# A change to a kernel

A Trainium2 kernel in raw Bass. Each change is traced through the code before it is run; then its result is given, and at the end why.

## The inputs

From the reference program:

~~~python
D_MODEL = 1024
BATCH = 1
SEQ = 512
DEPTH = 2
GRID_W = 64
CTX_LEN = 256
HEAD_DIM = 64
BLOCK = 128
EPS = 1e-6
ROPE_THETA = 10000.0
NEG_INF = -1e30
A_HEADS = 4
A_KV_HEADS = 2
WINDOW = 128
B_HEADS = 4
B_Q_RANK = 192
B_KV_RANK = 128
B_NOPE = 64
B_ROPE = 32
B_V = 64
C_HEADS = 4
C_QK = 32
C_V = 64
D_HEADS = 4
D_KV_HEADS = 2
N_EXPERTS = 16
CAPACITY_FACTOR = 2
D_EXPERT = 1024
A_COLS = A_HEADS * HEAD_DIM + 2 * A_KV_HEADS * HEAD_DIM
B_COLS = B_Q_RANK + B_KV_RANK + B_ROPE
C_COLS = 4 * C_HEADS * C_QK + C_HEADS * C_V
D_COLS = D_HEADS * HEAD_DIM + 2 * D_KV_HEADS * HEAD_DIM
IN_COLS = A_COLS + B_COLS + C_COLS + D_COLS
COL_SPLITS = (A_COLS, A_COLS + B_COLS, A_COLS + B_COLS + C_COLS)
MIX_WIDTH = A_HEADS * HEAD_DIM + B_HEADS * B_V + C_HEADS * C_V + D_HEADS * HEAD_DIM
kernel_name = "hybrid_parallel_heads_diffusion_block"
_drawn_inputs = setup_inputs
def setup_inputs(seed: int = 0) -> dict:
    key = jax.random.key(seed)
    ks = jax.random.split(key, 24)
    D, L = D_MODEL, DEPTH
    def nrm(i, shape, s):
        return jax.random.normal(ks[i], shape, jnp.float32) * s
    def gain(i, shape):
        return 1.0 + nrm(i, shape, 0.02)
    return {
        "x": nrm(0, (BATCH, SEQ, D), 1.0),
        "c": nrm(1, (BATCH, D), 1.0),
        "ctx": nrm(2, (BATCH, CTX_LEN, D), 1.0),
        "c_ctx": nrm(3, (D,), 1.0),
        "w_mod": nrm(4, (L, D, 6 * D), 0.5 * D ** -0.5),
        "b_mod": nrm(5, (L, 6 * D), 0.02),
        "g_attn": gain(6, (L, D)),
        "g_ffn": gain(7, (L, D)),
        "w_in": nrm(8, (L, D, IN_COLS), D ** -0.5),
        "a_sink": nrm(9, (L, A_HEADS), 0.5),
        "b_q_norm": gain(10, (L, B_Q_RANK)),
        "b_w_uq": nrm(11, (L, B_Q_RANK, B_HEADS * (B_NOPE + B_ROPE)), B_Q_RANK ** -0.5),
        "b_kv_norm": gain(12, (L, B_KV_RANK)),
        "b_w_ukv": nrm(13, (L, B_KV_RANK, B_HEADS * (B_NOPE + B_V)), B_KV_RANK ** -0.5),
        "c_lambda": nrm(14, (L, 4, C_QK), 0.1),
        "c_subln": gain(15, (L, C_V)),
        "d_q_norm": gain(16, (L, HEAD_DIM)),
        "d_k_norm": gain(17, (L, HEAD_DIM)),
        "w_out": nrm(18, (L, MIX_WIDTH, D), MIX_WIDTH ** -0.5),
        "w_router": nrm(19, (L, D, N_EXPERTS), D ** -0.5),
        "w_gate": nrm(20, (L, N_EXPERTS, D, D_EXPERT), D ** -0.5),
        "w_up": nrm(21, (L, N_EXPERTS, D, D_EXPERT), D ** -0.5),
        "w_down": nrm(22, (L, N_EXPERTS, D_EXPERT, D), D_EXPERT ** -0.5),
        "g_final": gain(23, (D,)),
    }
def setup_inputs(seed=0):
    import zlib
    import numpy as np
    out = dict(_drawn_inputs(seed))
    spreads = {}
    factors = {'g_attn': 8.0,
     'g_ffn': 5.832,
     'a_sink': 8.0,
     'b_q_norm': 8.0,
     'b_w_uq': 2.691,
     'b_kv_norm': 8.0,
     'c_lambda': 2.997,
     'c_subln': 8.0,
     'd_q_norm': 8.0,
     'd_k_norm': 8.0,
     'g_final': 2.905}
    for name, (base, spread) in spreads.items():
        noise = np.random.default_rng([zlib.crc32(name.encode()), seed]).standard_normal(out[name].shape)
        drawn = base * np.exp(spread * noise) if base else spread * noise
        out[name] = __import__('jax').numpy.asarray(drawn.astype(out[name].dtype))
    for name, factor in factors.items():
        out[name] = (out[name] * factor).astype(out[name].dtype)
    return out
~~~

## The kernel

This version passes the check below. Parts that the changes do not touch are left out, as marked.

~~~python
import math
from contextlib import ExitStack
import concourse.bass as bass
import numpy as np
from concourse import mybir
f32 = mybir.dt.float32
f32r = mybir.dt.float32r
u32 = mybir.dt.uint32
ALU = mybir.AluOpType
ACT = mybir.ActivationFunctionType
AX = mybir.AxisListType
P = 128
D, L = 1024, 2
KD = D // P
CTX, LAT = 256, 512
TC, TL = CTX // P, LAT // P
TT = TC + TL
NTOK = CTX + LAT
# ... lines 19 to 32 left out
STEPS = [(sec, t) for sec in range(len(SECTIONS)) for t in range(TT)]
NSTEP = len(STEPS)
SLOTS = 20
SCALE = [HD ** -0.5] * 4 + [B_QK ** -0.5] * 4 + [C_QK ** -0.5] * 8 + [HD ** -0.5] * 4
KTILE = [0] * 4 + [1, 2, 3, 4] + [5] * 4 + [6] * 4 + [7] * 4
LAST_SLOT = [0, 1, 2, 3, 4, 5, 6, 7, 9, 11, 13, 15, 16, 17, 18, 19]
# ... lines 39 to 42 left out
HALF = 3 * P
def keys_of(t, slot):
    if t < TC:
        return list(range(TC))
    if slot < 4:
        b = t - TC
        return list(range(TC)) + [TC + j for j in range(max(b - 1, 0), min(b + 1, TL - 1) + 1)]
# ... lines 50 to 61 stand in the diff
    if 4 <= slot < 8:
# ... lines 63 to 73 stand in the diff
    ready = {i * SLOTS + s + LAG: i * TURNS + v for i in range(len(tiles)) for v, s in enumerate(LAST_SLOT)}
    plan, waiting = [], None
    for s in range(n + LAG + 2):
        v = ready.get(s)
        i, at = divmod(s, SLOTS)
        jobs = []
        if at in QT_AT and i + 1 < len(tiles):
            jobs.append(("Q", i + 1, QT_AT.index(at)))
        if i and s < n:
            if at in OT_AT:
                jobs.append(("T", i - 1, OT_AT.index(at)))
            if at in OP_AT:
                jobs.append(("O", i - 1, OP_AT.index(at)))
# ... lines 87 to 89 left out
        plan.append((s if s < n else None, v, mult, jobs, ready.get(s + 1)))
    return plan
def tail_steps(plan, early):
    steps = [n for n, entry in enumerate(plan) if entry[0] is None][1:]
    return {step: n for n, step in enumerate(steps[:early])}
def norm_steps(plan):
    at = {pv // TURNS: n for n, (_, _, pv, _, _) in enumerate(plan) if pv is not None and pv % TURNS == 11}
    at[max(at)] = 1 + max(n for n, entry in enumerate(plan) if entry[4] is not None)
# ... lines 98 to 103 left out
ACT_DONE = np.cumsum([uses_act(*s) for s in STEPS])
DVE_DONE = np.cumsum([uses_dve(*s) for s in STEPS])
def k_jobs(tau):
    out = []
    if 0 <= tau < NSTEP and SECTIONS[STEPS[tau][0]][0] in ("A", "C1", "D"):
        out.append(tau)
    if 0 <= tau - 2 < TT:
        out.append(tau - 2)
# ... lines 112 to 122 left out
TURN_AT = {(8, 1): (0,), (8, 2): (1,), (9, 0): (2,), (9, 1): (3,), (9, 2): (4,), (10, 0): (5,), (10, 1): (6,), (10, 2): (7,)}
# ... lines 124 to 129 left out
PAIRS = TT // 2
# ... lines 131 to 134 left out
    last = max(i for _, _, _, jobs, _ in plan for _, i, _ in jobs)
# ... lines 136 to 140 left out
def backbone_program(nc, A, out):
    ctx = ExitStack()
    with ctx:
        def sb(name, cols, dt=f32, rows=P):
            return ctx.enter_context(nc.sbuf_tensor(name, [rows, cols], dt))
        def sem(name):
            return ctx.enter_context(nc.semaphore(name))
        def view(tensor, p0, n, col, *dims):
            w = tensor.shape[1]
            return bass.AP(tensor, p0 * w + col, [[w, n], *[list(d) for d in dims]])
        X = sb("X", TT * D)
        ident = sb("ident", P)
# ... lines 153 to 186 left out
        ar = sb("arena", AR)
# ... lines 188 to 193 left out
        KN = PX + 2560
# ... lines 195 to 198 left out
        KT, VV, QN = 0, 6144, 10752
        QNW = 1152
        MS1, MS2 = QN + 640, 5 * NTOK
        QN_AT = {"A": 0, "B": 256, "C1": 640, "D": 896}
# ... lines 203 to 205 left out
        RING = (0, 6144, 8192, 10240, 12288, 14336, 2048, 4096, 16384, 18432, 20480, 22528, 24576)
        OPEN = {0: 1, 1: 2, 6: 3}
        SW = (384, 256)
        NSLOT = (11, 13)
# ... lines 210 to 230 left out
        def raw_turned(k, t):
            return (QT if k < 4 else KT) + k * NTOK + t * P
# ... lines 233 to 238 left out
        psS = [ctx.enter_context(nc.psum_tensor(f"psS{i}", [P, 1024], f32)) for i in range(2)]
# ... lines 240 to 242 left out
        BANKS = [(psS[0], 0), (psS[0], 512), (psS[1], 0), (psS[1], 512), (psT, 0), (psT, 512), (psO, 0), (psM, 0)]
        def bank(b, p0=0, n=P, col=0, w=512):
            t, c = BANKS[b]
            return t[p0:p0 + n, c + col:c + col + w]
        def bankv(b, p0, n, col, *dims):
            t, c = BANKS[b]
            return view(t, p0, n, c + col, *dims)
# ... lines 250 to 267 left out
        Z = [sems(l, "sq xn ht htev htevd win0 win1 proj pact pdve dsq bsq bt btev bs bsa bsd kn kpe kt "
                     "S nb P mixed T PTa PTd O Og mj me y he gp ge cp ce xg") for l in range(L)]
        once = {n: sem(n) for n in "open want gd gt gtev rbp rb fg fgev yh yl wb wo lgev pe_ex prb at dup dupT ffn_done xready fxn_sq fxn xr lp st xt xtd lgp lgpc xp done silu prod hp Cn bn qs".split()}
# ... lines 271 to 276 left out
        def slot_filled(l, j):
            j += FIRST[l]
            i = j % NSLOT[l]
            earlier = MOD_FILLS[i] + sum(i < NSLOT[k] and (FIRST[k] + NLOAD - 1 - i) // NSLOT[k] + 1 for k in range(l))
            return s_w[i], 16 * (earlier + j // NSLOT[l] + 1)
        def late_bank(g):
            return 7 - (g - MOD_FRONT)
# ... lines 284 to 290 stand in the diff
        PLANS = [attention_plan(list(range(TT))), attention_plan(list(range(TC, TT)))]
        TILES = [list(range(TT)), list(range(TC, TT))]
        NCONST = 4 + 4 * L
        rows = nc.dram_tensor("normed_rows", (NTOK, D), f32).ap()
        FP = [places(l) for l in range(L)]
        stl_r, yh_r, yl_r = (nc.alloc_sbuf_tensor_at(name, [P, cols], f32r, offset=arena_at + 4 * FP[0][at])
                             for name, cols, at in (("selection_r", 2 * LAT + CTX, "STL"), ("output_high", 3 * D, "YH"),
# ... lines 298 to 300 left out
        def _(sp):
            def load(dst, src, s, columns=False):
                sp.dma_start(dst, src, allow_slow_non_contiguous=columns).then_inc(s, 16)
            def mod_chunk(n):
# ... lines 305 to 314 left out
                else:
                    sp.wait_ge(s_mused, KD) if i == 1 else sp.wait_ge(Z[0]["ht"], 2 * TT)
# ... lines 317 to 339 left out
            for l in range(L):
# ... lines 341 to 348 left out
                for sec, (_, c0, _, nc_) in enumerate(SECTIONS):
                    while l == 0 and mod_next[0] < len(MOD_CHUNKS) - MOD_LATE:
                        n = mod_next[0]
                        if sec < 2 or (n - MOD_SLOTS >= KD and MOD_STEP[n - MOD_SLOTS][0] >= (sec - 1) * TT):
# ... lines 353 to 355 left out
                    if sec >= 2:
                        sp.wait_ge(z["proj"], (sec - 1) * TT)
# ... lines 358 to 375 left out
                for j in range(FIRST[l] + NLOAD):
# ... lines 377 to 381 left out
                    elif last >= 0:
                        st, e = divmod(last - FIRST[l], QUAD)
                        sp.wait_ge(z["done"], groups_done(l, 0, st, 2 if l == 0 else e // 2))
                    if j < FIRST[l]:
                        _, r, k = MOD_CHUNKS[MOD_FRONT * KD + j]
                        slot = RING[j % NSLOT[l]]
                        load(ar[:, slot:slot + SLOT], A["w_mod"][L - 1, k * P:(k + 1) * P, r * 2048:(r + 1) * 2048], s_w[j % NSLOT[l]])
# ... lines 389 to 391 left out
                    w, kq, slot = A[("w_gate", "w_up", "w_down")[st // 4]], st % 4, RING[j % NSLOT[l]]
                    load(ar[:, slot:slot + SLOT].rearrange("p (k n) -> p k n", k=2),
# ... lines 394 to 403 left out
        def _(pool):
            nc.gpsimd.memset(modrow[:, :], 0.0).then_inc(s_bm0, 1)
            done = 0
            def powers(n):
                nonlocal done
                base = done
                with pool.Fori(0, n) as i:
                    pool.wait_ge(s_pin, i + (base + 1))
                    nc.gpsimd.tensor_tensor(pw[:, 8:16], pw[:, 0:8], pw[:, 16:24], ALU.pow).then_inc(s_pout, 1)
                done += n
            for l in range(L):
# ... lines 415 to 427 stand in the diff
                        exchanged(i + 1)
                    powers(1)
                powers(2)
                nx, F = SW[l] // P, FP[l]
                pool.wait_ge(s_xd, 16 * (l * TT + len(TILES[l])))
                for q in range(NQ):
# ... lines 434 to 439 left out
                    for i in range(nx):
# ... lines 441 to 443 left out
                        nc.gpsimd.indirect_dma_start(
                            out=ar[:, F["XG"] + i * D:F["XG"] + (i + 1) * D], out_offset=None, in_=rows,
                            in_offset=bass.IndirectOffsetOnAxis(ap=LIU[:, c:c + 1], axis=0),
                            bounds_check=NTOK - 1).then_inc(z["xg"] if q else s_g[i], 16)
            powers(1)
        @block.tensor
        def _(pe):
            def mm(o, lhsT, rhs, start=True, stop=True):
                return nc.tensor.matmul(o, lhsT, rhs, start=start, stop=stop)
            def tr(o, in_, n=P):
# ... lines 454 to 463 stand in the diff
                tr(bank(0, col=80 + 8 * k, w=L * KD // 2), view(ar, 0, L * KD // 2, GF + k, (2, P)), L * KD // 2)
            tr(bank(0, 0, 96, 64, 2 * L), vecq, 2 * L).then_inc(s_vt, 1)
            pe.wait_ge(s_scm, 1)
            def mod_mult(n):
                pe.wait_ge(s_w[n % 8], 16 * (n // 8 + 1))
                k = n % 8
                if k == 0 and n:
                    pe.wait_ge(s_mcol, n // 8)
                for j in range(4):
# ... lines 473 to 478 left out
                    last = mm(bank(2, 32 * j, 32), scm[:, k * 32:(k + 1) * 32], rhs, k == 0, k == 7)
                last.then_inc(s_mused, 1)
            def mod_transpose(g, b=2):
                pe.wait_ge(s_mrow, g + 1)
                for t in range(4):
# ... lines 484 to 487 left out
                    last = tr(bank(b, col=t * P, w=P), row)
                last.then_inc(s_mT, 1)
            def late_mod(n):
# ... lines 491 to 493 left out
                if k == 0:
                    mm(bank(b), ident[:, :], modrow[:, g * 512:(g + 1) * 512], True, False)
                for c in range(4):
                    a = RING[j % NSLOT[0]] + c * 512
                    last = mm(bank(b, 32 * c, 32), scm[:, k * 32:(k + 1) * 32], ar[:, a:a + 512], False, k == KD - 1)
# ... lines 499 to 501 left out
            for l in range(L):
                z = Z[l]
                def gates(sec, sent, banks, which=range(4)):
                    for n in which:
                        s, jj = n // 2, n % 2
                        j = 2 * (sec % 2) + jj
                        mm(bank(banks[n]), view(ident, 0, P, 32 * j + s, (0, P)),
                           modrow[:, l * 1536 + sec // 2 * 512:l * 1536 + sec // 2 * 512 + 512]).then_inc(z[sent], 1)
                def turned(t):
                    pe.wait_ge(z["xn"], t + 1)
                    for g in range(2):
                        if t >= 2:
                            pe.wait_ge(z["htev" if g == 0 else "htevd"], t - 1)
                        for c in range(4):
                            a = XN + t * D + (4 * g + c) * P
                            last = tr(bank(4 + 2 * (t % 2) + g, col=c * P, w=P), ar[:, a:a + P])
# ... lines 518 to 525 left out
                def job(kind, i, r):
# ... lines 527 to 534 left out
                    if kind == "Q":
                        a = qn + QN_AT[("A", "B", "D", "C1")[r]]
                        if r == 1:
                            for h in range(4):
                                last = tr(bank(b, 0, 96, h * P, P), ar[:, a + 96 * h:a + 96 * h + 96])
                        else:
                            for c in range(2):
                                last = tr(bank(b, col=c * P, w=P), ar[:, a + c * P:a + c * P + P])
                    elif kind == "T":
                        pe.wait_ge(z["Cn"], l * TT + i + 1)
                        for c in range(2):
                            a = OS + c * P
                            last = tr(bank(b, col=c * P, w=P), ar[:, a:a + P])
                    else:
# ... lines 549 to 551 left out
                        for k in range(KD):
                            a = WOUT + k * D + r * 512
                            last = mm(bank(b), ar[:, qn + k * P:qn + (k + 1) * P], ar[:, a:a + 512], k == 0, k == KD - 1)
# ... lines 555 to 557 left out
                for tau in range(NSTEP + 4):
                    for t in EARLY.get(tau, ()):
                        turned(t)
                    if tau < NSTEP:
# ... lines 562 to 574 left out
                        for k in range(KD):
                            a = WIN + sec % 2 * 4096 + k * ncol
                            h = HT0 + k * NTOK + t * P
# ... lines 578 to 581 left out
                            last = mm(bank(tau % NB, col=skip, w=ncol - skip), ar[:, h:h + P], ar[:, a + skip:a + ncol],
# ... lines 583 to 585 left out
                    if 0 <= b < TT:
                        pe.wait_ge(z["bn"], l * TT + b + 1)
                        if b:
                            pe.wait_ge(z["btev"], b)
                        else:
                            pe.wait_ge(z["htevd"], TT - 1)
                        noq = l == L - 1 and b < TC
                        if not noq:
                            for j in range(2):
                                tr(bank(5, 0, 96, j * P, P), ar[:, BN + 96 * j:BN + 96 * (j + 1)])
                        tr(bank(5, col=256, w=P), ar[:, BN + 192:BN + 320]).then_inc(z["bt"], 1)
                    b = tau - 2
                    if 0 <= b < TT:
# ... lines 599 to 602 left out
                        else:
                            pe.wait_ge(z["wb"], 32 * (l + 1))
                            pe.wait_ge(z["htev"], TT)
                            pe.wait_ge(z["htevd"], TT)
                        noq = l == L - 1 and b < TC
                        if not noq:
                            for j in range(2):
                                mm(bank(6, w=384), ar[0:96, CQT + j * P:CQT + (j + 1) * P], wuq[0:96, j * 384:(j + 1) * 384],
                                   j == 0, j == 1)
                        mm(bank(7), ar[:, CKVT:CKVT + P], wukv[:, :]).then_inc(z["bs"], 1)
                    if tau == NSTEP:
                        pe.wait_ge(z["pact"], int(ACT_DONE[NSTEP - TT - 1]))
                        pe.wait_ge(z["pdve"], int(DVE_DONE[NSTEP - TT - 1]))
                        pe.wait_ge(z["bsd"], TT)
                        pe.wait_ge(z["bsa"], TT)
                        for r in range(3):
                            job("Q", 0, r)
                    for i in k_jobs(tau - 1):
                        n = K_ORDER.index(i)
                        sec, t = STEPS[i]
                        name = SECTIONS[sec][0]
                        pe.wait_ge(z["kn"], n + 1)
                        if n >= 2:
                            pe.wait_ge(z["kt"], n - 1)
                        kb = KN + n % 2 * 384
                        if name == "B":
                            for h in range(4):
# ... lines 630 to 637 stand in the diff
                job("Q", 0, 3)
                pe.wait_ge(z["kt"], len(K_ORDER))
                n_tiles, end = len(tiles), jobs_through(PLANS[l], ("T", len(tiles) - 1, 0))
                def router_bias():
                    if l == 0:
                        pe.wait_ge(s_x, 16 * L)
                    for k in range(2 if l == 0 else 1):
                        for x in range(KD):
                            m, w = l * 96 + 48 + k * 8 + x, l * P + x * NE
                            last = mm(bank(5, col=k * NE, w=NE), view(modcol, 0, P, m, (0, P)), wrt[:, w:w + NE], x == 0, x == KD - 1)
                    last.then_inc(z["rbp"], 1)
                def turn_rows(n, h):
                    c = 2 * n + h
                    if c == 0:
                        pe.wait_ge(z["P"], len(tiles) * SLOTS)
                    if c >= 3:
                        pe.wait_ge(z["xt" if h else "xtd"], l * TT + (n if h else n - 1))
                    if n == n_tiles - 1:
                        pe.wait_ge(z["me"], end + 1 + h)
                    for x in range(4):
                        k = 4 * h + x
                        last = tr(bank(c % 3, col=x * P, w=P), view(X, 0, P, tiles[n] * D + k // 2 * 256 + k % 2, (2, P)))
# ... lines 660 to 663 left out
                def early_logits(b, ts):
                    pe.wait_ge(z["xt"], l * TT + tiles.index(ts[-1]) + 1)
                    pe.wait_ge(z["xtd"], l * TT + tiles.index(ts[-1]) + 1)
                    n = len(ts) * P
                    for k in range(KD):
                        a = raw_turned(k, ts[0])
                        last = mm(bank(b, 32 * (k % 4), 32, 0, n), router(ts[0], k, 32), ar[:, a:a + n], k < 4, k >= 4)
                    last.then_inc(s_lgx if ts[0] < TC else z["lgp"], 1)
                def by_token(ts):
# ... lines 673 to 676 left out
                    for t in ts:
                        last = mm(bank(3, col=t * NE, w=NE), ar[:, LGT + t * P:LGT + (t + 1) * P], sel[:, :])
                    return last
                def last_logits(h):
                    t = tiles[-1]
                    pe.wait_ge(z["xtd" if h else "xt"], l * TT + n_tiles)
                    for k in range(4 * h, 4 * h + 4):
                        a = raw_turned(k, t)
                        last = mm(bank(7, w=NE), ar[:, a:a + P], router(t, k, NE), k == 0, k == KD - 1)
# ... lines 686 to 688 left out
                for step, (s, v, pv, jobs, ahead) in enumerate(PLANS[l]):
                    if s is not None:
                        i, slot = divmod(s, SLOTS)
                        if slot == 0:
                            pe.wait_ge(z["me"], jobs_through(PLANS[l], ("Q", i, 3)) if i else len(Q_PLACE))
                            pe.wait_ge(z["qs"], exchanged_through(l, i, 0))
                        elif slot == 8:
# ... lines 696 to 707 stand in the diff
                            gates(2, "gt", (4, 5, 6, 4), range(3))
                        elif s == 1:
                            pe.wait_ge(z["gtev"], 4 * l + 1)
                            gates(2, "gt", (4, 5, 6, 4), range(3, 4))
                        elif s == 2:
                            pe.wait_ge(z["gtev"], 4 * l + 4)
                            router_bias()
                    if v is not None:
# ... lines 716 to 725 left out
                        for n, (_, at) in enumerate(places_of(tiles[i], LAST_SLOT[u])):
                            a = PB + s0 % 4 * NTOK + at
                            last = tr(psT[:, n * P:(n + 1) * P], ar[:, a:a + P])
                        last.then_inc(z["T"], 1)
                    if pv is not None:
# ... lines 731 to 733 left out
                        kt = [k for k, _ in places_of(tiles[i], LAST_SLOT[u])]
                        if pv >= 4 and (u % 4 == 0 if 8 <= u < 12 else u % 4 == 1):
                            pe.wait_ge(z["Og"], i * 4 + u // 4)
                        if 8 <= u < 12:
                            for n, k in enumerate(kt):
                                a, b = PT[pv % 3] + n * P, VV + k * 768 + VCOL[u]
                                last = mm(psO[:, u % 4 * P:(u % 4 + 1) * P], ar[:, a:a + P], ar[:, b:b + P], n == 0, n == len(kt) - 1)
                            last.then_inc(z["O"], 1)
                        elif u % 2:
                            for n, k in enumerate(kt):
                                for h in range(2):
                                    a, b = PT[(pv - 1 + h) % 3] + n * P, VV + k * 768 + VCOL[u] + 64 * h
                                    last = mm(psO[64 * h:64 * h + 64, u % 4 // 2 * P:(u % 4 // 2 + 1) * P], ar[:, b:b + 64],
                                              ar[:, a:a + P], n == 0, n == len(kt) - 1)
# ... lines 748 to 753 left out
                            pe.wait_ge(z["S"], len(tiles) * SLOTS)
# ... lines 755 to 759 left out
                def affinities(ts):
                    for t in ts:
                        o = bank(4, 0, NE, (t - TC) * P, P) if t >= TC else bank(5, 0, NE, t * P, P)
                        last = tr(o, gD[:, LG4 + t * NE:LG4 + (t + 1) * NE])
# ... lines 764 to 794 left out
                for n in range(2):
# ... lines 796 to 798 left out
                    tr(bank(4 + n, 0, P, 0, 48), ar[0:48, F["DUP"] + n * P:F["DUP"] + n * P + P], 48).then_inc(z["dupT"], 1)
# ... lines 800 to 807 left out
                turns = TURN_AT if wc else TURN_AT_2
# ... lines 809 to 812 left out
                def turn_tokens(q, x):
# ... lines 814 to 816 left out
                    for i in range(NX):
                        last = tr(bank(b, col=i * P, w=P), features(F["XG"] + i * D, x))
                    last.then_inc(z["gp"], 1)
                    free[b] = (z["ge"], KD * q - 4 + x + 1)
                def turn_hidden(q, g):
                    pe.wait_ge(z["prod"], hidden_tile(l, q, g))
                    for b in range(2):
                        take(6 + b)
                        for c in range(4):
                            last = tr(bank(6 + b, col=c * P, w=P), features(F["HID"] + g * D, 4 * b + c))
                        last.then_inc(z["hp"], 1)
                        free[6 + b] = (z["he"], (q * NX + g) * 2 + b + 1)
                def combine(q):
                    pe.wait_ge(z["st"], l * NQ + q + 1)
                    pe.wait_ge(z["yl" if wc else "y"], (q + 1) * NX)
                    for n, (t, h) in enumerate(CJ):
# ... lines 833 to 835 left out
                        for g in groups:
                            a = 2 * LAT + t * P if g == 2 else g * LAT + (t - TC) * P
                            if wc:
                                mm(bank(b), stl_r[:, a:a + P], view(yh_r, 0, P, 4 * h * W + g * P, (W, 4), (1, P)), g == groups[0], False)
                                r = g * D + h * 512
                                last = mm(bank(b), stl_r[:, a:a + P], yl_r[:, r:r + 512], False, g == groups[-1])
                            else:
                                a, r = a + F["STL"], F["HID"] + g * D + h * 512
                                last = mm(bank(b), ar[:, a:a + P], ar[:, r:r + 512], g == groups[0], g == groups[-1])
                        last.then_inc(z["cp"], 1)
                        free[b] = (z["ce"], q * len(CJ) + n + 1)
                def group(q, st, g):
# ... lines 848 to 868 left out
                    for h in range(2):
                        for k in range(2):
                            for e in experts:
                                a = src + (2 * kq + k) * W + col + e * n
                                r = RING[(FIRST[l] + (q * NSTAGE + st) * QUAD + e) % NSLOT[l]] + k * D + h * 512
                                p0 = n * (e - experts[0])
                                last = mm(bank(2 * g + h, p0, n), ar[:, a:a + n], ar[:, r:r + 512], kq == 0 and k == 0, kq == 3 and k == 1)
                    last.then_inc(z["done"], 1)
                for i in range(NX):
                    pe.wait_ge(s_g[i], 16 * (l + 1))
                    for x in range(KD):
                        if x == 5 and i == 0:
                            pe.wait_ge(z["lgev"], l + 1)
                        last = tr(bank(x, col=i * P, w=P), features(F["XG"] + i * D, x))
# ... lines 883 to 886 left out
                for q in range(NQ):
                    for st in range(NSTAGE):
                        for g in range(NX):
# ... lines 890 to 896 left out
                            if q < NQ - 1:
                                for x in turns.get((st, g), ()):
# ... lines 899 to 905 left out
        def _(act):
            def a_(o, i, f=ACT.Copy, **kw):
                return nc.scalar.activation(o, i, f, **kw)
# ... lines 909 to 916 left out
            load(ident[:, :], A["ident"], s_vec)
            for t in range(TT):
# ... lines 919 to 929 left out
            for l in range(L):
# ... lines 931 to 933 left out
                def job(kind, i, r):
# ... lines 935 to 943 left out
                    qt = QT + i % 2 * QTILES * P
# ... lines 945 to 952 left out
                def modulated_low(t):
# ... lines 954 to 957 left out
                    for k in range(4):
                        h = HT0 + k * NTOK + t * P
# ... lines 960 to 963 left out
                for tau in range(NSTEP + 4):
# ... lines 965 to 970 left out
                    if tau < NSTEP and uses_act(*STEPS[tau]):
# ... lines 972 to 986 left out
                        elif name == "A":
                            last = a_(ar[:, v:v + P], bank(b, col=384, w=P))
                            if t < TC:
                                n = K_ORDER.index(tau)
                                act.wait_ge(z["kpe"], n - 1)
                                if not noq:
                                    a_(view(ar, 0, P, QN + t * QNW + QN_AT["A"], (64, 2), (128, 2), (1, 64)),
                                       bankv(b, 0, P, 0, (128, 2), (64, 2), (1, 64)))
# ... lines 995 to 1000 left out
                        elif name == "C1":
                            n = K_ORDER.index(tau)
# ... lines 1003 to 1020 left out
                    if 0 <= b < TT:
# ... lines 1022 to 1031 left out
                    if 0 <= b < TT:
                        n = K_ORDER.index(b)
# ... lines 1034 to 1036 left out
                        a_(view(ar, 0, P, KN + n % 2 * 384, (96, 4), (1, 64)), bankv(7, 0, P, 0, (128, 4), (1, 64)))
                        a_(view(ar, 0, P, VV + b * 768 + 128, (64, 4), (1, 64)), bankv(7, 0, P, 64, (128, 4), (1, 64))).then_inc(z["bsa"], 1)
                    if tau == NSTEP:
                        for r in range(3):
                            job("Q", 0, r)
                    for i in k_jobs(tau - 1):
                        n = K_ORDER.index(i)
                        sec, t = STEPS[i]
                        name = SECTIONS[sec][0]
                        kb = 3 + n % 2
                        act.wait_ge(z["kpe"], n + 1)
# ... lines 1048 to 1057 stand in the diff
                    act.wait_ge(z["me"], jobs_through(PLANS[l], ("O", i, 1)))
                    t = tiles[i]
                    if i:
                        act.wait_ge(z["fxn_sq"], l * TT + i)
                    a_(ar[:, PB:PB + D], X[:, t * D:(t + 1) * D], ACT.Square, accum_out=ss[:, t:t + 1]).then_inc(z["fxn_sq"], 1)
                def store_rows(i):
                    t = tiles[i]
                    a = normed_row(l, i)
                    a_(ar[:, a:a + D], X[:, t * D:(t + 1) * D], ACT.Identity, scale=rn[:, t:t + 1]).then_inc(z["xr"], 1)
                    act.wait_ge(z["xr"], l * TT + i + 1)
                    act.dma_start(rows[t * P:(t + 1) * P, :], ar[:, a:a + D]).then_inc(s_xd, 16)
                def turned_rows(n):
                    act.wait_ge(z["xp"], 2 * (l * TT + n) + 1)
                    a_(view(ar, 0, P, raw_turned(0, tiles[n]), (NTOK, 4), (1, P)),
                       bankv(2 * n % 3, 0, P, 0, (P, 4), (1, P))).then_inc(z["xt"], 1)
# ... lines 1073 to 1078 left out
                for step, (s, v, pv, jobs, ahead) in enumerate(PLANS[l]):
# ... lines 1080 to 1087 left out
                    if s is not None:
                        i, slot = divmod(s, SLOTS)
                        par = i % 2 * SLOTS + slot
                        act.wait_ge(z["nb"], s + 1)
                        if s >= 4:
                            i4, s4 = divmod(s - 4, SLOTS)
                            u4 = next(u for u, x in enumerate(LAST_SLOT) if x >= s4)
                            act.wait_ge(z["T"], i4 * TURNS + u4 + 1)
                        n = half_width(tiles[i], slot)
                        a = PB + s % 4 * NTOK
                        if slot < 4:
                            a_(esk[:, i % 2 * 4 + slot:i % 2 * 4 + slot + 1], sink[:, l * 8 + slot:l * 8 + slot + 1], ACT.Exp,
                               bias=nb[:, par:par + 1])
                        a_(view(ar, 0, P, a, (n, 2), (1, n)), view(psS[s % 2], 0, P, 0, (512, 2), (1, n)), ACT.Exp, bias=nb[:, par:par + 1], scale=SCALE[slot],
# ... lines 1102 to 1147 left out
                for q in range(NQ):
                    for g in range(NX):
                        act.wait_ge(z["done"], groups_done(l, q, 3, g))
# ... lines 1151 to 1165 left out
                done = Z[l + 1]["sq"] if l < L - 1 else s_fin0
                for n, t in enumerate(tl):
                    act.wait_ge(z["ce"], (NQ - 1) * NC + 2 * (n + 1))
                    if n:
                        act.wait_ge(done, n)
                    c = t if l < L - 1 else n
                    j = VV if l < L - 1 else F["HIDT"]
                    a_(ar[:, j:j + D], X[:, t * D:(t + 1) * D], ACT.Square,
                       accum_out=ss[:, c:c + 1]).then_inc(done, 1)
        @block.vector
        def _(dve):
# ... lines 1177 to 1202 left out
            for k in range(2):
                V.tensor_copy(view(gcol, 0, P, L * KD + k, (KD, L), (2, KD // 2)), bankv(0, 0, P, 80 + 8 * k, (KD // 2, L), (1, KD // 2)))
            V.tensor_copy(view(bgcol, 0, P, 2, (3, L)), bank(0, col=V_BKV, w=L))
            link(V.tensor_copy(view(bgcol, 0, 96, 0, (3, L), (1, 2)), bankv(0, 0, 96, 64, (2, L), (1, 2))))
            def lambdas():
# ... lines 1208 to 1214 left out
                link(V.tensor_tensor(sel[:, :], ident[:, 0:NE], ident[:, 32:32 + NE], ALU.add))
                for g in (2, 3):
                    link(V.tensor_tensor(sel[:, :], sel[:, :], ident[:, 32 * g:32 * g + NE], ALU.add))
# ... lines 1218 to 1233 left out
            def mod_columns(g, b=2):
                l, r = divmod(g, 3)
                dve.wait_ge(s_mT, g + 1)
                for s in range(2):
                    last = V.tensor_copy(view(modcol, 0, P, l * 96 + 2 * r * 16 + s * 8, (16, 2), (4, 2), (1, 4)),
                                         bankv(b, 0, P, s, (64, 2), (32, 2), (P, 4)))
# ... lines 1240 to 1258 left out
            for l in range(L):
# ... lines 1260 to 1281 left out
                for tau in range(NSTEP + 4):
# ... lines 1283 to 1295 left out
                    if tau < NSTEP and uses_dve(*STEPS[tau]):
# ... lines 1297 to 1326 left out
                        else:
# ... lines 1328 to 1330 left out
                            kb = KN + n % 2 * 384
# ... lines 1332 to 1352 left out
                            qa = QN + t * QNW + QN_AT[name]
# ... lines 1354 to 1369 left out
                    if 0 <= b < TT:
# ... lines 1371 to 1373 left out
                        qa = QN + b * QNW + QN_AT["B"] + 64
# ... lines 1375 to 1412 left out
                def root_begin(i, n):
                    dve.wait_ge(z["fxn_sq"], l * TT + i + n)
# ... lines 1415 to 1418 left out
                def turned_rows(n):
                    dve.wait_ge(z["xp"], 2 * (l * TT + n) + 2)
                    V.tensor_copy(view(ar, 0, P, raw_turned(4, tiles[n]), (NTOK, 4), (1, P)),
                                  bankv((2 * n + 1) % 3, 0, P, 0, (P, 4), (1, P))).then_inc(z["xtd"], 1)
# ... lines 1423 to 1437 left out
                for step, (s, v, pv, jobs, ahead) in enumerate(PLANS[l]):
                    if ahead is not None:
                        i, u = divmod(ahead, TURNS)
                        s1 = i * SLOTS + LAST_SLOT[u]
                        p1 = i % 2 * SLOTS + LAST_SLOT[u]
# ... lines 1443 to 1454 left out
                        else:
                            V.tensor_scalar(ar[:, b:b + n], ar[:, b:b + n], rr[:, p1:p1 + 1], None, ALU.mult).then_inc(z["mixed"], 1)
                    if s is not None:
                        i, slot = divmod(s, SLOTS)
# ... lines 1459 to 1477 left out
                        else:
                            V.tensor_scalar(nb[:, par:par + 1], mx[:, par:par + 1], -SCALE[slot], None, ALU.mult).then_inc(z["nb"], 1)
# ... lines 1480 to 1490 left out
                    if pv is not None and pv % 4 == 3:
                        i, u = divmod(pv, TURNS)
                        g = u // 4
                        p0 = i % 2 * SLOTS
                        dve.wait_ge(z["O"], pv + 1)
                        if g == 2:
# ... lines 1497 to 1499 left out
                            V.tensor_tensor(view(ar, 0, P, OS, (128, 2), (64, 2), (1, 64)),
                                            bankv(6, 0, P, 0, (256, 2), (192, 2), (1, 64)),
                                            view(rr, 0, P, p0 + 8, (4, 2), (2, 2), (0, 64)), ALU.mult).then_inc(z["Og"], 1)
# ... lines 1503 to 1617 left out
                def gated(q, g):
                    dve.wait_ge(z["done"], groups_done(l, q, 7, g))
# ... lines 1620 to 1624 left out
                def hidden(q, g):
                    for b in range(2):
                        dve.wait_ge(z["hp"], 2 * hidden_tile(l, q, g) - 1 + b)
                        V.tensor_copy(view(ar, 0, P, HIDT + 4 * b * W + g * P, (W, 4), (1, P)),
                                      bankv(6 + b, 0, P, 0, (P, 4), (1, P))).then_inc(z["he"], 1)
                def weighted(q, g):
                    dve.wait_ge(z["done"], groups_done(l, q, 11, g))
# ... lines 1632 to 1680 left out
    col = np.arange(P)
    before = np.where(col[None, :] >= col[:, None], 0.0, NEG)
    after = np.where(col[None, :] <= col[:, None], 0.0, NEG)
# ... lines 1684 to 1715 left out
~~~

## The check

Each version is built for the chip and then run in the instruction-level simulator with its race detector on. The run must end, and the outputs must be finite and agree with the reference within bounds. A version can fail by a data race, a semaphore race, a deadlock, NaN or inf, wrong values, a read of memory that it has not written, or a refusal by the build. The simulator fills memory that was never written with NaN and refuses most reads of bytes that still belong to an earlier tile.

## Change 1, to the kernel above

~~~diff
--- before.py
+++ after.py
@@ -50,12 +50,31 @@
     return list(range(TT))
 def parity(t, slot):
     kt = keys_of(t, slot)
+    if 8 <= slot < 16:
+        kt = sorted(kt, key=lambda k: (k % 4, k))
     return [k for k in kt if k % 2 == 0], [k for k in kt if k % 2]
+def score_groups(t, slot):
+    out = []
+    for side, ks in enumerate(parity(t, slot)):
+        if 8 <= slot < 16:
+            for r in (side, side + 2):
+                part = [k for k in ks if k % 4 == r]
+                if part:
+                    out.append((r, part, 512 * side + ks.index(part[0]) * P))
+        else:
+            out.append((side, ks, 512 * side))
+    return sorted(out)
 def half_width(t, slot):
     return P * max(len(k) for k in parity(t, slot))
 def places_of(t, slot):
     w = half_width(t, slot)
     return [(k, side * w + n * P) for side, ks in enumerate(parity(t, slot)) for n, k in enumerate(ks)]
+def row_moves(turns, rows):
+    shift = turns * rows
+    if shift == 0:
+        return [(0, 0, P)]
+    size = 64 if shift == 64 else 32
+    return [(p, (p + shift) % P, size) for p in range(0, P, size)]
 def key_column(t):
     return t % 2 * HALF + t // 2 * P
 def query_place(slot, side):
@@ -63,11 +82,11 @@
         return slot, 0, 96
     if 8 <= slot < 16:
         c, j = divmod(slot - 8, 4)
-        return 12 + 2 * side + c, (32 * j + 64 * side) % P, 32
+        return 12 + 2 * side + c, (32 * j + 32 * side) % P, 32
     base, n = (0, slot) if slot < 4 else (8, slot - 16)
     c, j = divmod(n, 2)
     return base + 2 * side + c, (64 * j + 64 * side) % P, 64
-QTILES = 16
+QTILES = 20
 Q_PLACE = {0: 0, 1: 4, 2: 8, 3: 12}
 def attention_plan(tiles):
     n = len(tiles) * SLOTS
@@ -284,7 +303,7 @@
         def groups_done(l, q, st, g):
             return l * NQ * NSTAGE * (SW[0] // P) + (q * NSTAGE + st) * (SW[l] // P) + g + 1
         def exchanged_through(l, i, n):
-            return 2 * ((l * TT + i) * 3 + n + 1)
+            return 14 * (l * TT + i) + (0, 2, 4, 14)[n + 1]
         def hidden_tile(l, q, g):
             return l * NQ * (SW[0] // P) + q * (SW[l] // P) + g + 1
         block = ctx.enter_context(nc.Block())
@@ -415,13 +434,16 @@
                 z = Z[l]
                 powers(PAIRS + 2 * TT)
                 def exchanged(i):
+                    done = exchanged_through(l, i, -1)
                     for n, r in enumerate((0, 2, 3)):
                         pool.wait_ge(z["me"], jobs_through(PLANS[l], ("Q", i, r)) if i else r + 1)
                         a = QT + (i % 2 * QTILES + Q_PLACE[r]) * P
-                        nc.gpsimd.tensor_copy(ar[64:128, a + 256:a + 512], ar[0:64, a:a + 256]).then_inc(z["qs"], 1)
-                        pool.wait_ge(z["qs"], exchanged_through(l, i, n) - 1)
-                        nc.gpsimd.tensor_copy(ar[0:64, a + 256:a + 512], ar[64:128, a:a + 256]).then_inc(z["qs"], 1)
-                        pool.wait_ge(z["qs"], exchanged_through(l, i, n))
+                        for turn in range(1, 4 if r == 3 else 2):
+                            for p0, p1, np in row_moves(turn, 32 if r == 3 else 64):
+                                nc.gpsimd.tensor_copy(ar[p1:p1 + np, a + 256 * turn:a + 256 * turn + 256],
+                                                      ar[p0:p0 + np, a:a + 256]).then_inc(z["qs"], 1)
+                                done += 1
+                                pool.wait_ge(z["qs"], done)
                 exchanged(0)
                 for i in range(len(TILES[l])):
                     if i + 1 < len(TILES[l]):
@@ -454,10 +476,6 @@
                 return nc.tensor.transpose(o, in_, ident[0:n, 0:n])
             def features(a, x):
                 return view(ar, 0, P, a + x // 2 * 256 + x % 2, (2, P))
-            def swapped(b, col, a):
-                for j in range(2):
-                    last = mm(bank(b, 64 * (1 - j), 64, col, P), ar[:, a + 64 * j:a + 64 * j + 64], ident[:, :])
-                return last
             pe.wait_ge(s_vec, 16 * 7)
             tr(bank(0, col=0, w=NVEC), vec, NVEC)
             for k in range(2):
@@ -630,8 +648,7 @@
                                 last = tr(bank(3 + n % 2, 0, 96, h * P, P), ar[:, kb + h * 96:kb + (h + 1) * 96])
                         else:
                             for h in range(2 if name == "C1" else 1):
-                                a = kb + h * P
-                                last = swapped(3 + n % 2, h * P, a) if t % 2 else tr(bank(3 + n % 2, col=h * P, w=P), ar[:, a:a + P])
+                                last = tr(bank(3 + n % 2, col=h * P, w=P), ar[:, kb + h * P:kb + h * P + P])
                         last.then_inc(z["kpe"], 1)
                 pe.wait_ge(z["pact"], int(ACT_DONE[-1]))
                 pe.wait_ge(z["pdve"], int(DVE_DONE[-1]))
@@ -696,12 +713,12 @@
                             pe.wait_ge(z["qs"], exchanged_through(l, i, 2))
                         if s >= 2:
                             pe.wait_ge(z["P"], s - 1)
-                        for side, ks in enumerate(parity(tiles[i], slot)):
+                        for side, ks, col in score_groups(tiles[i], slot):
                             place, r0, nr = query_place(slot, side)
                             qa = QT + (i % 2 * QTILES + place) * P
                             a = KT + KTILE[slot] * NTOK + key_column(ks[0])
                             stride = key_column(ks[1]) - key_column(ks[0]) if len(ks) > 1 else P
-                            last = mm(psS[s % 2][:, 512 * side:512 * side + P * len(ks)], ar[r0:r0 + nr, qa:qa + P],
+                            last = mm(psS[s % 2][:, col:col + P * len(ks)], ar[r0:r0 + nr, qa:qa + P],
                                       view(ar, r0, nr, a, (stride, len(ks)), (1, P)))
                         last.then_inc(z["S"], 1)
                         if s == 0:
@@ -1048,10 +1065,13 @@
                         if name == "B":
                             last = a_(view(ar, 0, 96, KT + NTOK + key_column(t), (NTOK, 4), (1, P)), bankv(kb, 0, 96, 0, (P, 4), (1, P)))
                         elif name == "C1":
-                            last = a_(view(ar, 0, P, KT + 5 * NTOK + key_column(t), (NTOK, 2), (1, P)), bankv(kb, 0, P, 0, (P, 2), (1, P)))
+                            for p0, p1, np in row_moves(t % 4, 32):
+                                last = a_(view(ar, p1, np, KT + 5 * NTOK + key_column(t), (NTOK, 2), (1, P)),
+                                          bankv(kb, p0, np, 0, (P, 2), (1, P)))
                         else:
                             k0 = KT + (0 if name == "A" else 7) * NTOK + key_column(t)
-                            last = a_(ar[:, k0:k0 + P], bank(kb, w=P))
+                            for p0, p1, np in row_moves(t % 2, 64):
+                                last = a_(ar[p1:p1 + np, k0:k0 + P], bank(kb, p0, np, 0, P))
                         last.then_inc(z["kt"], 1)
                 job("Q", 0, 3)
                 def squares(i):
~~~

### Trace

1. The diff in order.
 - `parity` sorts slots 8 to 15 by (k % 4, k).
 - `score_groups` is new: it gives (turn, keys, column in psS).
 - `row_moves` is new: it gives (source row, target row, size).
 - `query_place` shifts C rows by 32*side instead of 64*side.
 - QTILES goes from 16 to 20, in the query area QT.
 - `exchanged_through` counts 14 on `qs` per tile instead of 6.
 - Pool's `exchanged` makes one copy per row move.
 - `swapped` is removed from the PE program.
 - The PE key transpose into banks 3 and 4 is now plain for every t.
 - The score matmuls loop over `score_groups`, writing psS[s % 2].
 - ScalarE evacuates keys by row moves, for C1 (32 rows) and for A and D (64 rows). `kt` is still raised once.

2. Key order. For a latent tile, keys_of is 0..5. The sort by (k % 4, k) gives 0, 4, 1, 5, 2, 3, so even is [0, 4, 2] and odd is [1, 5, 3]. Groups for slot 8: r=0 [0, 4] at column 0; r=2 [2] at ks.index(2)*128 = 256; r=1 [1, 5] at 512; r=3 [3] at 768. The stride for [0, 4] is key_column(4) - key_column(0) = 256, count 2. Do the later steps use the same order? `places_of` calls the same `parity`, and it drives both the psT transposes and the value products through `k`. Half width stays 384. Context tiles give [0] and [1] only. The order closes on `places_of`.

3. Rows. Head j of key tile t moves from rows 32j to (32j + 32*(t % 4)) % 128. For t = 5, `row_moves(1, 32)` gives (0,32,32), (32,64,32), (64,96,32), (96,0,32). t % 4 = 2 gives two moves of 64, and t % 4 = 3 gives (0,96,32), (32,0,32), (64,32,32), (96,64,32). The query of turn r is read from rows (32j + 32r) % 128, and key and query rows agree. For A and D, side 0 or 1 still shifts by 64, and `row_moves(t % 2, 64)` does the same to the keys.

4. Query places. C reads 12 + 2r + c: at most 12 + 6 + 1 = 19, below 20. Pool writes `a + 256 * turn` from place 12, so turns 1, 2, 3 fill places 14-15, 16-17, 18-19. Each turn covers all 128 rows, so all bytes are written before they are read, given the wait of step 5.

5. Semaphore `qs`. r=0 does 2 copies (total 2), r=2 does 2 (total 4), and r=3 does 4+2+4 = 10 (total 14), as in (0, 2, 4, 14). Tile 0 of layer 0 starts at done = 0; tile 1 at 14; layer 1 tile 0 at 84 = 6*14, which is where layer 0 ends. PE slot 0 waits for base + 2 and slot 8 for base + 14. Every copy is followed by a wait on its own count, so the order between Pool cores is held too. Pool's `exchanged` still waits only on `me` and on its own `qs` counts, and no new cycle appears. The counts hold.

6. Operand legality. Pool copies stay SBUF to SBUF, and ScalarE reads PSUM and writes SBUF in fp32. Starts are 0, 32, 64 or 96 with 32 rows, or 0 or 64 with 64 rows. Cross-row copies of 64 already stood in Pool. The Trainium skill does not state a ban on different input and output start rows. `kt` is raised by `last`, the final copy of an in-order ScalarE queue; the earlier copies precede it there and their completions are also in FIFO order. The name `np` becomes local to `exchanged` and to the ScalarE function; the printed ScalarE lines use no numpy.

7. Space. Two query buffers grow from 4096 to 5120 columns, 4 KiB per partition. The lines that place QT, its neighbours and AR are left out, so neither overlap nor overflow can be settled. Reuse of buffer i % 2 is otherwise as before, since jobs for tile i+1 run during tile i, when the scores of tile i-1 are issued.

8. Removal of `swapped`. Its only printed caller went with it. It carried no wait. The plain transpose fills the bank, and ScalarE now rotates.

9. Score matmuls and banks. Each psS tensor is 1024 fp32 wide, two banks. Before, side 0 wrote bank 0 from one row tile and side 1 wrote bank 1 from another. Now the sort puts the issue order at r = 0, 1, 2, 3. For slot 8 on a latent tile:
 - r=0: rows 0-31, bank 0, columns 0-255.
 - r=1: rows 32-63, bank 1, columns 512-767.
 - r=2: rows 64-95, bank 0, columns 256-383.
 - r=3: rows 96-127, bank 1, columns 768-895.
 Is anything between r=0 and r=2? `last.then_inc(z["S"], 1)` comes only after the loop, and no wait stands inside it. The Trainium skill's TensorE page says that matmuls on distinct row groups run concurrently, starting about 4 ns apart, while r=0 streams 256 columns. PE program order therefore does not keep the two apart in time. The PSUM page says that different row tiles may not access one bank at once, that software must synchronise them, and that two such writes to one bank × quadrant raise a collision. All outputs cover all four quadrants. Disjoint columns do not help.

10. Do other slots share this? Slots 0-3 and 16-19 have row tiles 0 and 64 in separate banks, and slots 4-7 use rows 0-95 for both sides. Slot s+2 waits `P` at s+1 before it reuses the psS tensor. The middle slot 11 (j=3) has rows 96, 0, 32, 64 for r = 0..3, so bank 0 again takes two row tiles. Slot 15, the last, is the same with key tile 6. Context tiles have one group per bank and are clean. The conflict first arises at the first latent tile, i = 2 in layer 0.

11. `start=True` of r=2 clears the written bits of bank 0, but r=0 is a single finished product and its data stays. No value fault follows there.

12. Weighing. Order, rows, counts and query places are consistent, so wrong values or a hang are unlikely. The unseen layout leaves some risk of a build refusal. The firm finding is the unordered pair of row tiles in one PSUM bank for slots 8-15 of every latent tile. The forecast is a PSUM bank conflict, reported as a data race; the doubt is whether the detector models row-tile concurrency between two matmuls of one queue.

Verdict before the run: it fails with a data race (chance of passing: 36 in 100).

### Result

The version failed with a data race.

~~~text
PsumBankConflict: PSUM bank conflict (core 0): PE WRITE(psS0) and the earlier PE WRITE(psS0) both use PSUM bank 0, partitions 0-31, and nothing orders them: the earlier instruction is PE instruction #861 and engine PE is only synchronized with PE instructions through #844. PSUM collision: two Tensor Engine matmuls from different row tiles (stationary operands at SBUF partitions 0 and 64, tiling mode 32x128) write the same PSUM bank quadrant (partitions 0-127 and 0-127) without ordering. The PE array runs different row tiles of one tiling mode concurrently; on trn2 this is NRT error 1004 (PSUM_COLLISION) at 4 or more fp32 columns per matmul and silently wrong sums at 1-2 columns.
Prior Instruction I-2824 :  PE Matmult wait:S[P_0]>=47 out=[dt.float32@psS0_set:[[1024, 128], [1, 256]]] in=[dt.float32@arena_set+3840:[[36864, 32], [256, 2], [1, 128]], dt.float32@arena_set+19200:[[36864, 32], [1, 128]]] start_tensor_calc=True stop_tensor_calc=True tile_size=(32, 128) tile_position=(0, 0) 
Current Instruction I-2826 :  PE Matmult out=[dt.float32@psS0_set+256:[[1024, 128], [1, 128]]] in=[dt.float32@arena_set+2363264:[[36864, 32], [1, 128]], dt.float32@arena_set+2379008:[[36864, 32], [1, 128]]] start_tensor_calc=True stop_tensor_calc=True tile_size=(32, 128) tile_position=(64, 0) 
~~~

## Trying a fix

Step 9 found this: psS0 bank 0 is written by r=0 at `tile_position=(0, 0)`, columns 0-255, and by r=2 at `(64, 0)`, columns 256-383, with PE synchronized only through #844. A completion wait between the pairs is needed, before `side == 2`, in slots 8 to 15.

~~~diff
--- before.py
+++ after.py
@@ -715,4 +715,7 @@
                             pe.wait_ge(z["P"], s - 1)
                         for side, ks, col in score_groups(tiles[i], slot):
+                            if side == 2:
+                                last.then_inc(z["kpe"], 1)
+                                pe.wait_ge(z["kpe"], len(K_ORDER) + 8 * (tiles[i] - TC) + slot - 7)
                             place, r0, nr = query_place(slot, side)
                             qa = QT + (i % 2 * QTILES + place) * P
~~~

The r=1 matmul raises `kpe` and matmuls complete in order, so r=0 is finished before r=2 starts. By then `kpe` likely stands at `len(K_ORDER)`, since PE waited for that `kt`; eight slots per latent tile continue the count, and the old ScalarE waits all lie earlier. The risks are a left-out use of `kpe`, an unseen overlap of the larger query area, and a detector that wants r=0 itself waited on. Passing is more likely than not. Chance of passing: 77 in 100.

The patched version passed the check.

The run confirms that one completion wait orders both pairs: r=0 before r=2 in bank 0, r=1 before r=3 in bank 1. It cures the fault in the simulator, and the patched version was not run on a chip. The four key turns stay. The overlap between the pairs is given up; r=2 also waits for r=1, which writes another bank. That `kpe` stands at `len(K_ORDER)` rested partly on left-out lines.

## Why change 1 failed

The deciding rule stands in the message and in the Trainium skill's PSUM page: different row tiles may not write one bank × quadrant at once, and software must order them. Before the change each side was one matmul with a bank of its own, and the `P` wait ordered the reuse of that bank. A chip would be harmed: the page gives a collision error for these widths.

The trace in hindsight. The forecast was right, by the real cause. Step 9 decided it, and step 10 placed it at the first latent tile, slot 8, where it arose. The result settles the doubt in step 12: the checker does model row tiles of one PE queue as concurrent. The build refusal that steps 7 and 12 left open did not occur. The patched version keeps `QTILES = 20` and passed, so the larger query area did no harm that the check could find, and the new order of keys, rows and `qs` counts (steps 2 to 5) gave right values.

To carry over. When a change splits one matmul into several that start at different SBUF partitions, list for each the row tile and the PSUM bank. Two row tiles of one tiling mode in one bank × quadrant need an ordering wait, an explicit drain or separate banks, even for disjoint columns on the same queue.
